# A change to a kernel

A Trainium2 kernel in raw Bass. Each change is traced through the code before it is run; then its result is given, and at the end why.

## The inputs

From the reference program:

~~~python
D_MODEL = 1024
BATCH = 1
SEQ = 256
DEPTH = 2
D_CONV = D_MODEL // 2
D_POOL = D_MODEL // 2
CONV_K = 31
POOL_WINDOWS = (2, 4, 8, 16)
N_POOL_GROUPS = len(POOL_WINDOWS)
POOL_GROUP = D_POOL // N_POOL_GROUPS
POOL_OUT_GROUP = D_MODEL // N_POOL_GROUPS
N_BRANCHES = 2
D_IN = 2 * D_CONV + D_POOL + N_BRANCHES * D_MODEL
N_EXPERT_GROUPS = 4
EXPERTS_PER_GROUP = 8
N_EXPERTS = N_EXPERT_GROUPS * EXPERTS_PER_GROUP
TOP_K = 2
D_EXPERT = D_MODEL // 4
N_MOD = 6
EPS = 1e-6
HEAD_DIM = 64
DIFF_HEADS = 4
DIFF_VDIM = 2 * HEAD_DIM
SB_HEADS = 8
DIFF_WIDTH = DIFF_HEADS * DIFF_VDIM
SB_WIDTH = SB_HEADS * HEAD_DIM
MIX_WIDTH = DIFF_WIDTH + SB_WIDTH
DIFF_QK = DIFF_HEADS * 2 * HEAD_DIM
SB_QK = SB_HEADS * HEAD_DIM
IN_WIDTH = 2 * DIFF_QK + DIFF_WIDTH + 2 * SB_QK + SB_WIDTH
Q_BLOCK = 128
PEER_HEADS = 8
N_KEYS = 128
N_EXPERTS_2 = N_KEYS * N_KEYS
PEER_TOPK = 16
HALF_Q = 128
QUERY_DIM = 2 * HALF_Q
TOKEN_CHUNK = 128
DEEPNORM_ALPHA = (2.0 * DEPTH) ** 0.25
LN_EPS = 1e-5
def setup_inputs(seed=0):
    out = dict(first_inputs(seed))
    for name, value in second_inputs(seed + 1).items():
        if name != "x":
            out[name + "_2"] = value
    return out
def setup_inputs(seed=0):
    import zlib
    import numpy as np
    out = dict(_drawn_inputs(seed))
    spreads = {}
    factors = {'conv_b': 3.312,
     'conv_ln_g': 2.701,
     'conv_ln_b': 4.582,
     'b_conv_out': 3.813,
     'b_router_group': 4.485,
     'b_router_expert': 4.693,
     'subln_g_2': 5.442}
    for name, (base, spread) in spreads.items():
        noise = np.random.default_rng([zlib.crc32(name.encode()), seed]).standard_normal(out[name].shape)
        drawn = base * np.exp(spread * noise) if base else spread * noise
        out[name] = __import__('jax').numpy.asarray(drawn.astype(out[name].dtype))
    for name, factor in factors.items():
        out[name] = (out[name] * factor).astype(out[name].dtype)
    return out
~~~

## The kernel

This version passes the check below. Parts that the changes do not touch are left out, as marked.

~~~python
import math
from contextlib import ExitStack
import concourse.bass as bass
import numpy as np
from concourse import mybir
F32 = mybir.dt.float32
BF16 = mybir.dt.bfloat16
F32R = mybir.dt.float32r
U32 = mybir.dt.uint32
I32 = mybir.dt.int32
ALU = mybir.AluOpType
ACT = mybir.ActivationFunctionType
AX = mybir.AxisListType
P = 128
D = 1024
T = 256
L = 2
KC = D // P
# ... lines 19 to 27 left out
HD = 64
DH, SH = 4, 8
PH, PTOP, NK = 8, 16, 128
# ... lines 31 to 34 left out
SLOTS = 3
TILE = 2048
HALF = TILE // 2
IN_T, POOL_T, CONV_T, OUT_T = 14, 1, 2, 4
J_IN = 0
J_POOL = J_IN + IN_T + 1
J_CONV = J_POOL + POOL_T
J_OUT = (J_IN + IN_T,) + tuple(range(J_CONV + CONV_T, J_CONV + CONV_T + OUT_T - 1))
TILES1 = J_OUT[-1] + 1
MEAN_AT, VAR_AT = 11, 12
IN2_T, WO_T, WQ_T, KEY_T, U_T = 12, 4, 8, 1, NK // 2
QK_T = 8
VALUE_TILES = range(QK_T, IN2_T)
J_WO = IN2_T
J_WQ = J_WO + WO_T
# ... lines 50 to 54 left out
LIN2_T = IN2_T + WO_T + WQ_T
THREE = (1, 3, 5, 7, 9, 11, 12, 13)
PAIR_OF = {j: m for m, j in enumerate(THREE + J_OUT)}
PAIRS1 = len(PAIR_OF)
PAIR_BASE2 = L * PAIRS1
X_BASE2 = 2 * L
# ... lines 61 to 67 left out
BLOCKS = [((3, 0, 128),),
# ... lines 69 to 162 left out
LB = 3
UN_POOL, UN_CONV, UN_OUT, UN_ROUT = 14, 18, 22, 26
UNITS1 = 27
UN_WO, UN_WQ, UN_SC, UN_U = 12, 16, 24, 32
# ... lines 167 to 180 left out
COL2, NCOL2 = columns([("subln_g", 1), ("keep", 1), ("lambda_init", 1), ("ln1_g", KC), ("ln1_b", KC),
                       ("ln2_g", KC), ("ln2_b", KC), ("lam_q", 2 * HD), ("lam_k", 2 * HD)])
COLC, NCOLC = columns([("final_g", KC), ("c", KC)])
def program(nc, w_ada, wstream, w_moe, x_in, params1, params2, consts, inv_count, out):
    ctx = ExitStack()
    with ctx:
        def sb(name, shape, dt=F32):
            return ctx.enter_context(nc.sbuf_tensor(name, shape, dt))
        def sem(name):
            return ctx.enter_context(nc.semaphore(name))
        slot = [sb(f"slot{i}", [P, TILE]) for i in range(SLOTS)]
        w_hi = [sb(f"w_hi{i}", [P, HALF], F32R) for i in range(2)]
        w_lo = [sb(f"w_lo{i}", [P, HALF], F32R) for i in range(2)]
        arena = sb("arena", [P, NK, T])
        xT = sb("xT", [P, KC, T])
        iota = sb("iota", [P, 2 * T])
        ident = sb("ident", [P, P])
        ones = sb("ones", [P, P])
        later = sb("later", [P, P])
        zeros = sb("zeros", [P, P], BF16)
        par1 = sb("par", [P, max(NCOL1, NCOL2 + T)])
        par2 = par1
# ... lines 203 to 213 left out
        rsm = sb("rsm", [P, 16])
# ... lines 215 to 223 left out
        x_hi, x_lo = x_parts[:, 0], x_parts[:, 1]
        act_hi = [x_parts[:, 0, b, :] for b in range(2)]
        act_lo = [x_parts[:, 1, b, :] for b in range(2)]
        def par(t, cols, name):
            a, b = cols[name]
            return t[:, a:b]
# ... lines 230 to 236 left out
        SQ, H = area(0, 8), area(8, 8)
# ... lines 238 to 267 left out
        ALIBI = area(24, 8).rearrange("p (h b) t -> p h b t", h=DH)
        SCO = [area(32 + 2 * i, 2) for i in range(2)]
        EXO = [area(36 + 2 * i, 2) for i in range(2)]
# ... lines 271 to 274 left out
        SW = 384
        ZS, LS, WW = (flat(70 + 12 * i, 12).rearrange("p (g t) -> p g t", g=SH) for i in range(3))
# ... lines 277 to 303 left out
        acc = ctx.enter_context(nc.psum_tensor("acc", [P, 4, 512], F32))
        duo = ctx.enter_context(nc.psum_tensor("duo", [P, 2, 512], F32))
        lin = [ctx.enter_context(nc.psum_tensor(f"lin{i}", [P, 512], F32))[:, :] for i in range(LB - 1)]
# ... lines 307 to 313 left out
        slot_free = [sem(f"slot_free{i}") for i in range(SLOTS)]
        hi_ready = sem("hi_ready")
        split_ready = sem("split_ready")
        act_lo_ready = sem("act_lo_ready")
        hi_used = sem("hi_used")
        half_done = sem("half_done")
# ... lines 320 to 334 left out
        lin_free = sem("lin_free")
# ... lines 336 to 356 left out
        x_hi_ready, x_lo_ready = sem("x_hi_ready"), sem("x_lo_ready")
        alibi_made = sem("alibi_made")
        lam_in, lam_exp = sem("lam_in"), sem("lam_exp")
        sc_done, smax_ready, e_ready = sem("sc_done"), sem("smax_ready"), sem("e_ready")
# ... lines 361 to 364 left out
        sums_done, wl_ready, ww_ready = sem("sums_done"), sem("wl_ready"), sem("ww_ready")
# ... lines 366 to 369 left out
        hot_ready, scaled_hot, applied = sem("hot_ready"), sem("scaled_hot"), sem("applied")
        g_done, gated = sem("g_done"), sem("gated")
# ... lines 372 to 378 stand in the diff
        def ada_range(l):
            return (0 if l == 0 else ADA_GROUPS * l * KC), min(ADA_GROUPS * (l + 1), ADA_GROUPS * L - 1) * KC
        def ada_groups_of(l):
            first, last = ada_range(l)
            return range(first // KC + 1, last // KC + 1)
        block = ctx.enter_context(nc.Block())
        @block.sync
        def _(sp):
# ... lines 387 to 411 left out
            for l in range(L):
                first, last = ada_range(l)
# ... lines 414 to 489 left out
        def _(pe):
# ... lines 491 to 506 left out
            def linear(count, j, rhs, unit, base_unit, chunks=None):
                w = loaded(count, j)
                pe.wait_ge(lin_free, base_unit + unit + 1)
                bank = lin[unit % LB]
# ... lines 511 to 529 left out
            zero_row = zeros[:, 0:1].to_broadcast([P, 512])
            def keep_going(bank, n):
                for _ in range(n):
                    mm(bank, zeros[:, :], zero_row, start=True, stop=True)
            def open_acc():
                for b in range(4):
                    mm(acc[:, b, :], zeros[:, :], zero_row, start=True, stop=False)
            def half_tile(rings, c, j0, pairs, outs, closed, x_low=None, x_first=False, x_high=None, close=None):
                pe.wait_ge(hi_ready, pairs * 2 + c + 1)
                hi, lo = w_hi[c % 2], w_lo[c % 2]
# ... lines 540 to 545 stand in the diff
                            pe.wait_ge(x_high[0], x_high[1] + (i // 2 + 1))
                        add(out_, hi[:, cols_], x[0], start=(closed and i == 0), stop=False)
                if x_low is not None:
                    pe.wait_ge(*x_low)
                for out_, terms in outs:
                    for cols_, x in terms:
                        last = add(out_, hi[:, cols_], x[1], start=False, stop=False)
                last.then_inc(hi_used, 1)
                if c % 2 == 0:
                    pe.wait_ge(split_ready, pairs + c // 2 + 2)
                else:
                    j = j0 + c // 2
                    pe.wait_ge(slot_free[j % SLOTS], rings + j // SLOTS + 2)
# ... lines 559 to 570 stand in the diff
                return slice(k * P, (k + 1) * P), (x_hi[:, k, :], x_lo[:, k, :])
            def ada_part(group, k, tile, closed):
                if k == 0:
# ... lines 574 to 585 left out
            def ada_tiles(first, last):
                for n in range(first, last):
# ... lines 588 to 590 left out
                    if k == KC - 1:
                        mm(ADA_SUM[:, :], zeros[:, :], zero_row, start=False, stop=True).then_inc(ada_summed, 1)
            norm_sum(0, range(KC))
            for k in range(KC):
                if k < KC - 2:
                    pe.wait_ge(first_loaded[k // 2], 32)
                else:
                    pe.wait_ge(first_loaded[k - 3], 16)
# ... lines 599 to 606 stand in the diff
                if l >= 1:
                    norm_sum(2 * l, range(KC))
                    keep_going(acc[:, 0, :], 13)
                def three_pass(j, unit, event=None):
                    pe.wait_ge(lin_free, units + unit + 1)
                    for n in range(2):
                        first = n == 0 and event is not None
                        half_tile(rings, n, j, l * PAIRS1 + PAIR_OF[j],
                                  [(lin[unit % LB][:, n * T:(n + 1) * T], [whole_x(k) for k in range(KC)])], True,
                                  (x_lo_ready, event + 1) if first else None,
                                  x_high=(x_hi_ready, event * (KC // 2)) if first else None)
# ... lines 618 to 632 left out
                for g in range(CC):
                    pe.wait_ge(lin_free, units + UN_POOL + g + 1)
                    bank = lin[(UN_POOL + g) % LB]
# ... lines 636 to 638 left out
                    last.then_inc(slot_free[J_POOL % SLOTS] if g == CC - 1 else part_done, 1)
                pe.wait_ge(cvs_ready, l + 1)
                for j in range(CONV_T):
                    w = loaded(rings, J_CONV + j)[:, :].rearrange("p (k n) -> p k n", k=CC)
                    for half in range(2):
                        u = UN_CONV + 2 * j + half
                        pe.wait_ge(lin_free, units + u + 1)
                        for n in range(2):
                            for k in range(CC):
                                m = (2 * half + n) * P
# ... lines 649 to 682 stand in the diff
                        norm_sum(2 * l + 1, range(2 * j - 2, 2 * j))
                norm_sum(2 * l + 1, range(2 * OUT_T - 2, 2 * OUT_T))
                keep_going(acc[:, 0, :], 13)
                pe.wait_ge(lin_free, units + UN_ROUT + 1)
                rw = par(par1, COL1, "router_w").rearrange("p (k n) -> p k n", k=KC)
# ... lines 688 to 736 left out
                def gate_up(p):
                    pe.wait_ge(act_ready, l * MOE_BLOCKS + p)
                    final = len(BLOCKS[p]) - 1
# ... lines 740 to 761 left out
                def down(p, read=None):
                    pe.wait_ge(act_t_ready, l * MOE_BLOCKS + p + 1)
                    pe.wait_ge(y_lo_ready, l * Y_PARTS + p)
                    final = len(BLOCKS[p]) - 1
# ... lines 766 to 782 left out
                def spread(p, read=None):
                    pe.wait_ge(y_lo_ready, l * Y_PARTS + p + 1)
                    for n in range(KC):
# ... lines 786 to 791 left out
                        if p == MOE_BLOCKS - 1 and n % 2 == 1:
                            mm(acc[:, n // 2, :], zeros[:, :], zero_row, start=False, stop=True).then_inc(moe_done, 1)
# ... lines 794 to 801 left out
                    turn_act(p, down(p - 1))
                spread(MOE_BLOCKS - 2)
# ... lines 804 to 821 stand in the diff
                        if v >= 1:
                            pe.wait_ge(lin_free, units + (QK_T + v + LB))
                        mm(bank[:, :], zeros[:, :], zero_row, start=True, stop=False)
                    outs = [(bank[:, th * T:(th + 1) * T],
                             [(slice(k * T, (k + 1) * T),
                               [x_parts[:, q, 4 * a + k, th * P:(th + 1) * P] for q in range(2)])
                              for k in range(KC // 2)]) for th in range(TH)]
                    half_tile(rings, 2 * (QK_T + v) + a, 0, pairs, outs, False, x_first=True)
                    if a == 1:
                        mm(bank[:, :], zeros[:, :], zero_row, start=False, stop=True).then_inc(values_done, 1)
# ... lines 832 to 838 stand in the diff
                        pe.wait_ge(smax_ready, l * 8 + d - 1)
                    for m in range(2):
                        r = slice(m * HD, (m + 1) * HD)
                        last = mm(acc[:, 2 * (d % 2) + m, 0:(b + 1) * P], DQ[r, h, b * P:(b + 1) * P],
# ... lines 843 to 846 left out
                def sb_scores(hh):
                    if hh >= 2:
                        pe.wait_ge(zs_ready, l * SH + hh - 1)
                    bank, r, c = sb_bank[hh % 2], sb_rows(hh), hh // 2
                    mm(bank[:, 0:T], SKT[r, c, 0:P], SQT[r, c, :], start=True, stop=True)
                    mm(bank[:, T:SW], SKT[r, c, P:T], SQT[r, c, P:T], start=True, stop=True).then_inc(z_done, 1)
                def sb_sums(hh):
                    pe.wait_ge(sp_ready, l * (SH // 2) + (hh // 2 + 1))
# ... lines 855 to 863 stand in the diff
                        for hh in (4 * w4 + 2 * q, 4 * w4 + 2 * q + 1):
                            o, c = sb_bank[w4][sb_rows(hh), :], hh // 2 % 2
                            mm(o[:, c * T:(c + 1) * T], SV[:, 0, hh * HD:(hh + 1) * HD], WW[:, hh, 0:T],
                               start=True, stop=False)
                            last = mm(o[:, c * T + P:(c + 1) * T], SV[:, 1, hh * HD:(hh + 1) * HD],
                                      WW[:, hh, T:SW], start=False, stop=True)
                    last.then_inc(spv_done, 1)
                pe.wait_ge(lin_free, units + QK_T + LB)
# ... lines 872 to 914 left out
                def ln_turn(n):
                    keep_going(stat, 15)
                    for j in range(4):
# ... lines 918 to 924 left out
                        last.then_inc(ln_turned, 1)
                pe.wait_ge(dln_ready, l + 1)
                residual()
                for k in range(KC):
                    if k % 4 == 0:
                        pe.wait_ge(mixt_hi if k == 0 else mixt_split, l + 1 if k == 0 else l * 2 + 2)
                    half_tile(rings, 2 * J_WO + k, 0, pairs,
                              token_outs(lambda th: [x_parts[:, q, k, th * P:(th + 1) * P] for q in range(2)]),
                              False, (mixt_split, l * 2 + 1) if k == 0 else None, x_first=True,
                              close=acc_done if k == KC - 1 else None)
                    if k == 0:
                        pe.wait_ge(wl_ready, l * SH + SH)
# ... lines 937 to 946 stand in the diff
                    th, q = divmod(s, 4)
                    pe.wait_ge(lin_free, units + UN_SC + s + 1)
                    for a in range(4):
                        hp = 4 * q + a
                        last = mm(lin[(UN_SC + s) % LB][:, a * P:(a + 1) * P], QT[:, hp, th * P:(th + 1) * P],
                                  w[:, hp, :], start=True, stop=True)
                    last.then_inc(slot_free[J_KEY % SLOTS] if s == 7 else part_done, 1)
                pairs_u = pairs + LIN2_T
                def u_half(c, i):
                    out_ = lin[(UN_U + c // 2) % LB][:, c % 2 * T:(c % 2 + 1) * T]
# ... lines 957 to 985 left out
                def v_tile(j, i, final=False):
                    for a in range(2):
                        outs = token_outs(lambda th: (act_hi[a][:, th * P:(th + 1) * P],
                                                      act_lo[a][:, th * P:(th + 1) * P]))
                        half_tile(rings + i, 2 * j + a, J_V, pairs_u + i * SLOTS + U_T, outs, False,
                                  (act_lo_ready, l * (2 * U_T) + i * (2 * SLOTS) + (2 * j + a + 1)), x_first=True,
                                  close=acc_done if final and a == 1 else None)
# ... lines 993 to 998 left out
        def _(act):
# ... lines 1000 to 1004 left out
            def high_part(rings, c, j0, pairs, arena_col=None, final=None, before=-1):
                j = j0 + c // 2
                number = pairs * 2
                act.wait_ge(w_loaded[j % SLOTS], (rings + j // SLOTS + 1) * 16)
                act.wait_ge(hi_used, number + c + 1)
                if c % 2 == 0:
                    act.wait_ge(split_ready, pairs + c // 2 + 1)
                else:
                    j_odd = j + before
                    act.wait_ge(slot_free[j_odd % SLOTS], rings + j_odd // SLOTS + 2)
                last = A(w_hi[c % 2][:, :], slot[j % SLOTS][:, (c % 2) * HALF:(c % 2 + 1) * HALF], ACT.Copy)
                if arena_col is not None:
                    act.wait_ge(half_done, number + c + 1)
                    if final is not None:
                        act.wait_ge(gated, final)
                    last = A(act_hi[c % 2].unsqueeze(1), arena[:, bass.ds(arena_col, 1), :], ACT.Copy)
                last.then_inc(hi_ready, 1)
# ... lines 1022 to 1046 left out
            def root_table():
                A(lamb[:, 11:12], ones[:, 0:1], ACT.Sqrt)
            def square(k):
                A(SQ[:, k], xT[:, k], ACT.Square).then_inc(sq_ready, 1)
            def modulated(q, count, made):
                act.wait_ge(mod_made, made)
                shift = mod[:, 3 * q * KC:(3 * q + 1) * KC]
                for k in range(KC):
                    act.wait_ge(scaled_x, count + k + 1)
                    A(H[:, k], H[:, k], ACT.Identity, scale=gain[:, q * KC + k:q * KC + k + 1],
                      bias=shift[:, k:k + 1]).then_inc(h_ready, 1)
# ... lines 1058 to 1076 left out
            for l in range(L):
                units = l * UNITS1
# ... lines 1079 to 1082 left out
                def high_of(j, c):
                    m = PAIR_OF[j]
                    behind = [t for t in PAIR_OF if PAIR_OF[t] == m - 1]
                    high_part(l * (TILES1 // SLOTS), c, j, l * PAIRS1 + m, before=(behind[0] if behind else -1) - j)
                dsts = [UA[:, 0:2], SG[:, 0:2], UA[:, 2:4], SG[:, 2:4], UP[:, 0:2], UP[:, 2:4]]
                dsts += [GA[:, 2 * q:2 * q + 2] for q in range(4)] + [GB[:, 2 * q:2 * q + 2] for q in range(4)]
                for j, dst in enumerate(dsts):
# ... lines 1090 to 1093 left out
                    A(dst, unit1(l, j)[:, :].rearrange("p (c t) -> p c t", c=2), func).then_inc(lin_free, 1)
                    at = ada_range(l)[0] + ADA_STEP * j
                    if at % KC == 0 and j > 0 and at <= ada_range(l)[1]:
                        ada_mods_out(at // KC)
                    if (at + ADA_STEP) % KC == 0 and at + ADA_STEP <= ada_range(l)[1]:
                        ada_rows_out((at + ADA_STEP) // KC)
# ... lines 1100 to 1106 stand in the diff
                            last = A(CVS[:, k], CVN[:, k], ACT.Silu, scale=g[:, k:k + 1], bias=b[:, k:k + 1])
                        last.then_inc(cvs_ready, 1)
                ps = par(par1, COL1, "pool_scale")
                for j in range(4):
                    bank = unit1(l, UN_POOL + j)
                    for n in range(2):
# ... lines 1113 to 1118 stand in the diff
                        high_of(J_OUT[j + 1], 0)
                        high_of(J_OUT[j + 1], 1)
                    act.wait_ge(x_added, l * ADDS1 + j + 1)
                    square(2 * j)
                    act.wait_ge(lin_free, units + UN_OUT + j + 1 + LB)
# ... lines 1124 to 1126 left out
                for i, b in enumerate((0, 2, 1, 3)):
                    act.wait_ge(tok_turned, l * 2 + i // 2 + 1)
                    A(XTOK[0][:, b * 512:(b + 1) * 512], acc[:, b, :], ACT.Copy).then_inc(tok_hi, 1)
# ... lines 1130 to 1138 left out
                def y_high(p):
# ... lines 1140 to 1142 left out
                    if p < MOE_BLOCKS - 1:
                        A(Y_HI[:, :], duo[:, :, :].rearrange("p b n -> p (b n)"), ACT.Identity,
                          scale=slot_w[:, p % 2:p % 2 + 1]).then_inc(y_hi_ready, 1)
                    else:
                        for n in range(2):
                            act.wait_ge(y_done, l * Y_PARTS + p + 1 + n)
                            A(Y_HI[:, n * 512:(n + 1) * 512], duo[:, n, :], ACT.Identity,
                              scale=slot_w[:, p % 2:p % 2 + 1]).then_inc(y_hi_ready, 1)
                for p in range(MOE_BLOCKS):
# ... lines 1152 to 1159 left out
                    A(BACK, TURNED[:, 0:2 * P + 4], ACT.Copy).then_inc(act_t_ready, 1)
# ... lines 1161 to 1168 left out
            high_part(L * (TILES1 // SLOTS), 1, 0, PAIR_BASE2)
            for k in range(KC):
# ... lines 1171 to 1180 stand in the diff
                for j in range(QK_T):
                    high_part(rings, 2 * j + 2, 0, pairs)
                    high_part(rings, 2 * j + 3, 0, pairs)
                    which, half = divmod(j, 2)
                    A((DQ, DK, SQT, SKT)[which][:, 2 * half:2 * half + 2],
                      unit2(l, j)[:, :].rearrange("p (c t) -> p c t", c=2), ACT.Copy).then_inc(lin_free, 1)
                def values_out(v):
                    act.wait_ge(values_done, l * len(VALUE_TILES) + (v + 1))
                    which, half = divmod(v, 2)
                    A((DV, SV)[which][:, :, half * T:(half + 1) * T],
                      lin[1][:, :].rearrange("p (c t) -> p c t", c=2), ACT.Copy).then_inc(lin_free, 1)
                act.wait_ge(lam_in, l + 1)
                A(lamb[:, 2:4], lamb[:, 0:2], ACT.Exp).then_inc(lam_exp, 1)
                def ln_normalized(n, name_g, name_b):
                    act.wait_ge(var_ready, l * 2 + n + 1)
                    A(LN_STD, LN_STD, ACT.Sqrt).then_inc(std_ready, 1)
                    act.wait_ge(ln_scaled, l * 2 + n + 1)
                    for b in range(2):
# ... lines 1199 to 1217 stand in the diff
                def move(d):
                    b, h = divmod(d, DH)
                    act.wait_ge(tr_done, l * 8 + d + 1)
                    A(ATT_T[:, h, 0:b + 1, b * P:(b + 1) * P],
                      lin[0][:, 0:(b + 1) * P].rearrange("p (k q) -> p k q", k=b + 1),
                      ACT.Copy).then_inc(tr_out, 1)
                def sb_decay(hh):
                    act.wait_ge(zs_ready, l * SH + hh + 1)
# ... lines 1226 to 1228 left out
                def sb_log(q):
                    pair = slice(2 * q, 2 * q + 2)
                    A(LS[:, pair], LS[:, pair], ACT.Ln, bias=1.0).then_inc(l1_ready, 1)
                def sb_weights(q):
                    pair = slice(2 * q, 2 * q + 2)
# ... lines 1234 to 1257 left out
                A(DRS, accT[:, 0:4, :], ACT.Ln, scale=1.0 / (2 * HD), bias=EPS_COL).then_inc(dln_ready, 1)
                act.drain()
                A(DRS, DRS, ACT.Exp, scale=-0.5).then_inc(drs_ready, 1)
                for q in range(4):
                    sb_weights(q)
                for w4 in range(2):
# ... lines 1264 to 1270 stand in the diff
                    if j < WQ_T - 1:
                        high_part(rings, 2 * (J_WQ + j) + 2, 0, pairs)
                        high_part(rings, 2 * (J_WQ + j) + 3, 0, pairs)
                    else:
                        high_part(rings, 0, J_U, pairs + LIN2_T)
                    A(QT[:, 2 * j:2 * j + 2], unit2(l, UN_WQ + j)[:, :].rearrange("p (c t) -> p c t", c=2),
                      ACT.Copy).then_inc(lin_free, 1)
                for s in range(8):
                    th, q = divmod(s, 4)
                    A(SC[th][:, 4 * q:4 * q + 4, :],
                      unit2(l, UN_SC + s)[:, :].rearrange("p (a n) -> p a n", a=4),
                      ACT.Copy).then_inc(lin_free, 1)
                pairs = l * PAIRS2 + (PAIR_BASE2 + LIN2_T)
# ... lines 1284 to 1308 left out
                def gelu_parts(t):
                    done = tokens_gated(t)
                    bank = lin[(UN_U + t) % LB][:, :].rearrange("p (c t) -> p c t", c=2)
# ... lines 1312 to 1317 left out
                def scale_group(g):
                    act.wait_ge(hot_ready, l * G4 + (g + 1))
                    for t in range(4):
                        last = A(hot[:, g % HOTS, 0, t, :], hot[:, g % HOTS, 0, t, :], ACT.Identity,
                                 scale=gatesT[:, 4 * g + t:4 * g + t + 1])
# ... lines 1323 to 1331 left out
                with act.Fori(0, U_T // SLOTS) as i:
                    for c in range(2 * SLOTS):
# ... lines 1334 to 1339 stand in the diff
            act.wait_ge(final_ready, 1)
            act.dma_start(out[:, :, :], xT[:, :, :]).then_inc(stored, 16)
            act.wait_ge(stored, 16)
        @block.vector
        def _(dve):
            V = nc.vector
            TT, TS, STT = V.tensor_tensor, V.tensor_scalar, V.scalar_tensor_tensor
# ... lines 1347 to 1377 left out
            for l in range(L):
                units = l * UNITS1
# ... lines 1380 to 1383 left out
                def modulation(layer, a, b, q, name, groups):
                    bias = par(par1, COL1, "b_ada")
# ... lines 1386 to 1400 left out
                def low_of(j, c):
                    low_part(c, j, 2 * (l * PAIRS1 + PAIR_OF[j]))
# ... lines 1403 to 1449 left out
                TT(PLD, PLD, UP, ALU.subtract).then_inc(pooled_ready, 1)
# ... lines 1451 to 1457 left out
                low_of(13, 0)
                low_of(13, 1)
                rstd(l * 3 + 2)
# ... lines 1461 to 1471 stand in the diff
                    if u % 2 == 0:
                        dve.wait_ge(part_done, l * PARTS1 + 4 + u // 2)
                    else:
                        j = J_CONV + u // 2
                        dve.wait_ge(slot_free[j % SLOTS], l * (TILES1 // SLOTS) + j // SLOTS + 2)
                    bank = lin[(UN_CONV + u) % LB]
# ... lines 1478 to 1480 left out
                    last.then_inc(lin_free, 1)
# ... lines 1482 to 1707 left out
                for n in range(KC):
                    if n % 2 == 0:
                        dve.wait_ge(moe_done, l * 4 + n // 2 + 1)
                    STT(xT[:, n], accT[:, n, :], mod[:, 5 * KC + n:5 * KC + n + 1], xT[:, n],
                        ALU.mult, ALU.add).then_inc(x_added, 1)
# ... lines 1713 to 1715 left out
            rstd(L * 3 + 1)
            fg = par(cst, COLC, "final_g")
# ... lines 1718 to 1724 stand in the diff
            def ln_statistics(done, root_value):
                for b in range(4):
                    dve.wait_ge(acc_done, done + (b + 1))
                    V.bn_stats(LN_STATS[:, b, :], acc[:, b, :])
# ... lines 1729 to 1732 left out
                TS(LN_STD, LN_MV[:, :, 1], EPS2, None, ALU.add).then_inc(var_ready, 1)
# ... lines 1734 to 1736 left out
                STT(LN_SHIFT, LN_MV[:, :, 0], -1.0, LN_SCALE, ALU.mult, ALU.mult)
                dve.drain().then_inc(ln_scaled, 1)
# ... lines 1739 to 1757 stand in the diff
                def moved2(u):
                    dve.wait_ge(lin_free, units + u + 1 + LB)
# ... lines 1760 to 1775 left out
                def shifted(d):
                    b, h = divmod(d, DH)
# ... lines 1778 to 1790 stand in the diff
                    a = 4 * (d % 2)
                    dve.wait_ge(e_ready, l * 8 + d + 1)
                    V.reciprocal(rsm[:, a + 2:a + 4], rsm[:, a + 2:a + 4])
# ... lines 1794 to 1799 left out
                    STT(ATT[d % 2][:, 0, 0:kv], EXO[d % 2][:, 1, 0:kv], rsm[:, a + 3:a + 4],
                        EXO[d % 2][:, 0, 0:kv], ALU.mult, ALU.add).then_inc(att_ready, 1)
# ... lines 1802 to 1804 left out
                def sb_softplus(q):
                    pair = slice(2 * q, 2 * q + 2)
# ... lines 1807 to 1833 left out
                V.tensor_copy(x_hi[:, 0:4, :], MIXT[:, 0:4]).then_inc(mixt_hi, 1)
                dve.drain()
                TT(x_lo[:, 0:4, :], MIXT[:, 0:4], x_hi[:, 0:4, :].bitcast(F32), ALU.subtract).then_inc(mixt_split, 1)
                for w4 in range(2):
                    dve.wait_ge(spv_hi, l * 2 + w4 + 1)
                    c = slice(4 + 2 * w4, 6 + 2 * w4)
# ... lines 1840 to 1850 stand in the diff
                    for s in range(n):
                        V.max(topv[:, s, 0:8], vals[:, s, :])
# ... lines 1853 to 1943 left out
                def gated_columns(t):
                    dve.drain()
                    dve.wait_ge(gelu_ready, l * (U_T - C_TAIL // 2) + (t - C_TAIL // 2 + 1))
                    done = tokens_gated(t)
                    if done > 0:
                        a = arena[:, 2 * t:2 * t + 2, 0:done]
                        bank = lin[(UN_U + t) % LB][:, :].rearrange("p (c t) -> p c t", c=2)
# ... lines 1951 to 1968 left out
                with dve.Fori(0, U_T // SLOTS) as i:
                    for c in range(2 * SLOTS):
                        low_part(c, J_V + c // 2, number + i * 6 + 2 * U_T, i * 6 + c)
                for c in range(U_T // SLOTS * 6, 2 * U_T):
# ... lines 1973 to 1979 stand in the diff
    import concourse.bacc as _bacc
    from concourse.bass_utils import run_bass_kernel_spmd as _run
# ... lines 1982 to 2026 left out
    par2 = np.stack([np.concatenate([
# ... lines 2028 to 2053 left out
~~~

## The check

Each version is built for the chip and then run in the instruction-level simulator with its race detector on. The run must end, and the outputs must be finite and agree with the reference within bounds. A version can fail by a data race, a semaphore race, a deadlock, NaN or inf, wrong values, a read of memory that it has not written, or a refusal by the build. The simulator fills memory that was never written with NaN and refuses most reads of bytes that still belong to an earlier tile.

## Change 1, to the kernel above

~~~diff
--- before.py
+++ after.py
@@ -372,7 +372,7 @@
         gelu_ready = sem("gelu_ready")
         acc_done, ln_scaled = sem("acc_done"), sem("ln_scaled")
         near_ready, far_ready = sem("near_ready"), sem("far_ready")
-        ln_turned, x_chunks = sem("ln_turned"), sem("x_chunks")
+        ln_turned, x_hi_odd = sem("ln_turned"), sem("x_hi_odd")
         final_ready, stored = sem("final_ready"), sem("stored")
         def turned_bank(j):
             return lin[j][:, :] if j < LB else acc[:, 0, :]
@@ -540,6 +540,25 @@
                 def add(out_, w, x, start, stop):
                     a, b = (x, w) if x_first else (w, x)
                     return mm(out_, a, b, start=start, stop=stop)
+                if close is not None:
+                    if c % 2 == 0:
+                        pe.wait_ge(split_ready, pairs + c // 2 + 2)
+                    else:
+                        pe.wait_ge(slot_free[(j0 + c // 2) % SLOTS], rings + (j0 + c // 2) // SLOTS + 2)
+                    if x_low is not None:
+                        pe.wait_ge(*x_low)
+                    for out_, terms in outs:
+                        final = out_ is outs[-1][0]
+                        for cols_, x in terms:
+                            add(out_, hi[:, cols_], x[0], start=False, stop=False)
+                            last = add(out_, hi[:, cols_], x[1], start=False, stop=False)
+                            if final:
+                                last.then_inc(hi_used, 1)
+                            last = add(out_, lo[:, cols_], x[0], start=False, stop=False)
+                            if final:
+                                last.then_inc(half_done, 1)
+                        mm(out_, zeros[:, :], zero_row, start=False, stop=True).then_inc(close, 1)
+                    return
                 for out_, terms in outs:
                     for i, (cols_, x) in enumerate(terms):
                         if x_high is not None and i % 2 == 0:
@@ -559,12 +578,28 @@
                 for out_, terms in outs:
                     for i, (cols_, x) in enumerate(terms):
                         last = add(out_, lo[:, cols_], x[0], start=False, stop=(closed and i == len(terms) - 1))
-                    if close is not None:
-                        if out_ is outs[-1][0]:
-                            last.then_inc(half_done, 1)
-                        mm(out_, zeros[:, :], zero_row, start=False, stop=True).then_inc(close, 1)
-                if close is None:
-                    last.then_inc(half_done, 1)
+                last.then_inc(half_done, 1)
+            def first_tile(rings, t, pair, bank, highs, low):
+                outs = [bank[:, n * T:(n + 1) * T] for n in range(2)]
+                def add(n, w, x):
+                    for k in range(KC):
+                        last = mm(outs[n], w[n][:, k * P:(k + 1) * P], x[:, k, :], start=False, stop=False)
+                    return last
+                mm(bank[:, :], zeros[:, :], zero_row, start=True, stop=False)
+                pe.wait_ge(hi_ready, 2 * pair + 2)
+                for k in range(KC):
+                    if k % 2 == 0:
+                        pe.wait_ge(*highs[k // 2])
+                    for n in range(2):
+                        mm(outs[n], w_hi[n][:, k * P:(k + 1) * P], x_hi[:, k, :], start=False, stop=False)
+                pe.wait_ge(split_ready, pair + 2)
+                add(0, w_lo, x_hi)
+                pe.wait_ge(x_lo_ready, low)
+                add(0, w_hi, x_lo).then_inc(hi_used, 1)
+                add(1, w_hi, x_lo).then_inc(hi_used, 1)
+                pe.wait_ge(slot_free[t % SLOTS], rings + t // SLOTS + 2)
+                add(1, w_lo, x_hi).then_inc(half_done, 1)
+                mm(bank[:, :], zeros[:, :], zero_row, start=False, stop=True).then_inc(half_done, 1)
             def gather_bank(k):
                 return acc[:, k % 7, :] if k % 7 < 4 else lin[k % 7 - 4]
             def whole_x(k):
@@ -599,8 +634,11 @@
                 last = ada_part(0, k, FIRST_ADA[k], True)
                 if k in (2, 3):
                     last.then_inc(ada_free[k - 2], 1)
+                if k in (3, 5):
+                    keep_going(acc[:, 0, :], 5 if k == 3 else 2)
             last.then_inc(ada_summed, 1)
             ada_turn(0)
+            keep_going(acc[:, 0, :], 4)
             for l in range(L):
                 rings = l * (TILES1 // SLOTS)
                 units = l * UNITS1
@@ -649,34 +687,12 @@
                                 last = mm(lin[u % LB][:, n * T:(n + 1) * T], w[:, k, m:m + P], CVS[:, k, :],
                                           start=(k == 0), stop=(k == CC - 1))
                         last.then_inc(slot_free[(J_CONV + j) % SLOTS] if half else part_done, 1)
-                def first_out():
-                    pair, event = l * PAIRS1 + PAIR_OF[J_OUT[0]], 2 * l + 1
-                    pe.wait_ge(lin_free, units + UN_OUT + 1)
-                    bank = lin[UN_OUT % LB]
-                    outs = [bank[:, n * T:(n + 1) * T] for n in range(2)]
-                    mm(bank[:, :], zeros[:, :], zero_row, start=True, stop=False)
-                    pe.wait_ge(hi_ready, 2 * pair + 2)
-                    for k in range(KC):
-                        if k % 2 == 0:
-                            pe.wait_ge(x_hi_ready, event * (KC // 2) + k // 2 + 1)
-                        for n in range(2):
-                            mm(outs[n], w_hi[n][:, k * P:(k + 1) * P], x_hi[:, k, :], start=False, stop=False)
-                    pe.wait_ge(split_ready, pair + 2)
-                    pe.wait_ge(slot_free[J_OUT[0] % SLOTS], rings + J_OUT[0] // SLOTS + 2)
-                    for n in range(2):
-                        for k in range(KC):
-                            mm(outs[n], w_lo[n][:, k * P:(k + 1) * P], x_hi[:, k, :], start=False, stop=False)
-                    pe.wait_ge(x_lo_ready, event + 1)
-                    for n in range(2):
-                        for k in range(KC):
-                            last = mm(outs[n], w_hi[n][:, k * P:(k + 1) * P], x_lo[:, k, :], start=False, stop=False)
-                            if (n, k) == (1, 0):
-                                last.then_inc(half_done, 1)
-                        last.then_inc(hi_used, 1)
-                    mm(bank[:, :], zeros[:, :], zero_row, start=False, stop=True).then_inc(half_done, 1)
                 for j in range(OUT_T):
                     if j == 0:
-                        first_out()
+                        pe.wait_ge(lin_free, units + UN_OUT + 1)
+                        event = 2 * l + 1
+                        first_tile(rings, J_OUT[0], l * PAIRS1 + PAIR_OF[J_OUT[0]], lin[UN_OUT % LB],
+                                   [(x_hi_ready, event * (KC // 2) + q + 1) for q in range(KC // 2)], event + 1)
                     else:
                         three_pass(J_OUT[j], UN_OUT + j)
                     if j >= 1:
@@ -804,18 +820,21 @@
                 spread(MOE_BLOCKS - 1, down(MOE_BLOCKS - 1))
             norm_sum(2 * L, range(KC))
             keep_going(acc[:, 0, :], 13)
-            with pe.Fori(0, L) as l:
+            for l in range(L):
                 rings = l * (TILES2 // SLOTS) + L * (TILES1 // SLOTS)
                 units = l * UNITS2 + BASE2
                 stat0 = l * 4 + (L * 4 + 1)
                 pairs = l * PAIRS2 + PAIR_BASE2
-                def split_linear(t, event=None):
+                def split_linear(t):
                     for n in range(2):
-                        first = n == 0 and event is not None
                         half_tile(rings, 2 * t + n, 0, pairs,
-                                  [(lin[t % LB][:, n * T:(n + 1) * T], [whole_x(k) for k in range(KC)])], True,
-                                  (x_lo_ready, X_BASE2 + event + 1) if first else None,
-                                  x_high=(x_hi_ready, (X_BASE2 + event) * (KC // 2)) if first else None)
+                                  [(lin[t % LB][:, n * T:(n + 1) * T], [whole_x(k) for k in range(KC)])], True)
+                def first_linear(t, event):
+                    evens, odds = X_BASE2 * (KC // 2) + 2 * event, 2 * event
+                    pe.wait_ge(*((x_hi_odd, odds + 1) if t % LB == 1 else (x_hi_ready, evens + 1)))
+                    first_tile(rings, t, pairs + t, lin[t % LB],
+                               [(x_hi_ready, evens + 1), (x_hi_odd, odds + 1), (x_hi_ready, evens + 2), (x_hi_odd, odds + 2)],
+                               X_BASE2 + event + 1)
                 def value_half(v, a):
                     bank = lin[1]
                     if a == 0:
@@ -832,7 +851,10 @@
                 pe.wait_ge(alpha_made, 1)
                 for j in range(QK_T):
                     pe.wait_ge(lin_free, units + j + 1)
-                    split_linear(j, l * 2 if j == 0 else None)
+                    if j == 0:
+                        first_linear(j, l * 2)
+                    else:
+                        split_linear(j)
                 def scores(d):
                     b, h = divmod(d, DH)
                     if d >= 2:
@@ -855,9 +877,8 @@
                     if hh >= 2:
                         pe.wait_ge(wl_ready, l * SH + hh - 1)
                     bank = sb_bank[hh % 2]
-                    mm(bank[:, 0:T], later[:, :], LS[:, hh, 0:T], start=True, stop=False)
-                    mm(bank[:, P:T], ones[:, :], LS[:, hh, T:SW], start=False, stop=True)
-                    mm(bank[:, T:SW], later[:, :], LS[:, hh, T:SW], start=True, stop=True).then_inc(sums_done, 1)
+                    mm(bank[:, 0:SW], later[:, :], LS[:, hh, :], start=True, stop=False)
+                    mm(bank[:, P:T], ones[:, :], LS[:, hh, T:SW], start=False, stop=True).then_inc(sums_done, 1)
                 def sb_values(w4):
                     for q in range(2):
                         pe.wait_ge(ww_ready, l * (SH // 2) + (2 * w4 + q + 1))
@@ -937,10 +958,12 @@
                         sb_values(0)
                         sb_values(1)
                 ln_turn(0)
-                pe.wait_ge(x_chunks, l * 8 + (KC + 2))
                 for t in range(J_WQ, J_WQ + WQ_T):
-                    pe.wait_ge(lin_free, units + t + 1)
-                    split_linear(t, l * 2 + 1 if t == J_WQ else None)
+                    if t == J_WQ:
+                        first_linear(t, l * 2 + 1)
+                    else:
+                        pe.wait_ge(lin_free, units + t + 1)
+                        split_linear(t)
                 pe.wait_ge(lin_free, units + UN_SC + LB)
                 w = loaded(rings, J_KEY)[:, :].rearrange("p (s n) -> p s n", s=HP)
                 for s in range(8):
@@ -1100,7 +1123,6 @@
                     if j == VAR_AT:
                         root(l * 4 + 3, DCONV)
                         high_of(J_OUT[0], 0)
-                        high_of(J_OUT[0], 1)
                         act.wait_ge(cvn_ready, l + 1)
                         g, b = par(par1, COL1, "ln_g"), par(par1, COL1, "ln_b")
                         for k in range(CC):
@@ -1113,6 +1135,7 @@
                         last = A(YB[:, 2 * j + n], bank[:, n * T:(n + 1) * T], ACT.Identity,
                                  scale=ps[:, 2 * j + n:2 * j + n + 1])
                     last.then_inc(lin_free, 1)
+                high_of(J_OUT[0], 1)
                 root_table()
                 for j in range(OUT_T):
                     if j + 1 < OUT_T:
@@ -1171,10 +1194,10 @@
                 act.wait_ge(scaled_x, L * 2 * KC + k + 1)
                 last = A(x_hi[:, k, :], H[:, k], ACT.Copy)
                 if k % 2 == 1:
-                    last.then_inc(x_hi_ready, 1)
+                    last.then_inc(x_hi_odd if k % 4 == 3 else x_hi_ready, 1)
             for k in range(KC):
-                A(xT[:, k, :], H[:, k], ACT.Copy).then_inc(x_chunks, 1)
-            with act.Fori(0, L) as l:
+                A(xT[:, k, :], H[:, k], ACT.Copy)
+            for l in range(L):
                 units = l * UNITS2 + BASE2
                 rings = l * (TILES2 // SLOTS) + L * (TILES1 // SLOTS)
                 pairs = l * PAIRS2 + PAIR_BASE2
@@ -1199,19 +1222,18 @@
                         A(ZN[:, 1, b * 512:(b + 1) * 512], acc[:, 2 + b, :], ACT.Identity,
                           scale=LN_SCALE[:, 1:2], bias=LN_SHIFT[:, 1:2]).then_inc(far_ready, 1)
                     g, b = par(par2, COL2, name_g), par(par2, COL2, name_b)
-                    for k in range(KC):
-                        act.wait_ge(ln_turned, l * 8 + (n * 4 + k // 2 + 1))
-                        last = A(xT[:, k, :], turned_bank(k // 2)[:, k % 2 * T:(k % 2 + 1) * T], ACT.Identity,
-                                 scale=g[:, k:k + 1], bias=b[:, k:k + 1])
-                        if k % 2 == 1:
-                            last.then_inc(x_chunks, 1)
-                        elif n == 0:
-                            last.then_inc(lin_free, 1)
+                    for j in (0, 2):
+                        act.wait_ge(ln_turned, l * 8 + (n * 4 + j + 1))
+                        for k in (2 * j, 2 * j + 1):
+                            A(xT[:, k, :], turned_bank(j)[:, k % 2 * T:(k % 2 + 1) * T], ACT.Identity,
+                              scale=g[:, k:k + 1], bias=b[:, k:k + 1])
+                        act.drain()
+                        A(x_hi[:, 2 * j:2 * j + 2, :], xT[:, 2 * j:2 * j + 2, :], ACT.Copy).then_inc(x_hi_ready, 1)
                 def soft(d):
                     b = d // DH
                     act.wait_ge(smax_ready, l * 8 + d + 1)
                     for m in range(2):
-                        last = A(EXO[d % 2][:, m, 0:(b + 1) * P], SCO[d % 2][:, m, 0:(b + 1) * P], ACT.Exp,
+                        last = A(EXO[d % 2][:, m, 0:(b + 1) * P], SCO[d % 2][:, m, 0:(b + 1) * P], ACT.Exp, scale=-1.0,
                                  bias=rsm[:, 4 * (d % 2) + m:4 * (d % 2) + m + 1],
                                  accum_out=rsm[:, 4 * (d % 2) + 2 + m:4 * (d % 2) + 3 + m])
                     last.then_inc(e_ready, 1)
@@ -1264,7 +1286,10 @@
                     act.wait_ge(spv_done, l * 2 + w4 + 1)
                     A(x_hi[:, 4 + 2 * w4:6 + 2 * w4], sb_bank[w4][:, :].rearrange("p (c t) -> p c t", c=2),
                       ACT.Copy).then_inc(spv_hi, 1)
-                for c in range(2 * J_WO + 1, 2 * J_WQ + 2):
+                for c in range(2 * J_WO + 1, 2 * J_WQ):
+                    high_part(rings, c, 0, pairs)
+                root_table()
+                for c in range(2 * J_WQ, 2 * J_WQ + 2):
                     high_part(rings, c, 0, pairs)
                 ln_normalized(0, "ln1_g", "ln1_b")
                 for j in range(WQ_T):
@@ -1334,6 +1359,7 @@
                         high_part(rings + i, c, J_V, pairs + i * 3 + U_T, i * 6 + c, l + 1 if c == 0 else None)
                 for c in range(U_T // SLOTS * 6, 2 * U_T):
                     high_part(rings, c, J_V, pairs + U_T, c)
+                root_table()
                 for c in range(2):
                     high_part(rings + TILES2 // SLOTS, c, 0, pairs + 2 * U_T)
                 ln_normalized(1, "ln2_g", "ln2_b")
@@ -1461,11 +1487,11 @@
                 TT(CVN, CVN, over(RSTD, CC), ALU.mult).then_inc(cvn_ready, 1)
                 modulation(l, 2 * KC, 6 * KC, 1, "ffn_g", ADA_GROUPS * (l + 1))
                 low_of(J_OUT[0], 0)
-                low_of(J_OUT[0], 1)
                 moved(UN_POOL + 3)
                 for u in range(4):
                     c = slice(2 * u, 2 * u + 2)
                     TT(YB[:, c], YB[:, c], GB[:, c], ALU.mult)
+                low_of(J_OUT[0], 1)
                 bo = par(par1, COL1, "b_out")
                 for u in range(4):
                     c = slice(2 * u, 2 * u + 2)
@@ -1718,7 +1744,7 @@
             for k in range(KC):
                 STT(H[:, k], xT[:, k], fg[:, k:k + 1], RSTD[:, 0], ALU.mult, ALU.mult).then_inc(scaled_x, 1)
             for k in range(KC):
-                dve.wait_ge(x_hi_ready, X_BASE2 * (KC // 2) + k // 2 + 1)
+                dve.wait_ge(*((x_hi_odd, k // 4 + 1) if k % 4 >= 2 else (x_hi_ready, X_BASE2 * (KC // 2) + k // 4 + 1)))
                 last = TT(x_lo[:, k, :], H[:, k], x_hi[:, k, :].bitcast(F32), ALU.subtract)
             last.then_inc(x_lo_ready, 1)
             dve.drain().then_inc(layer_end2, 1)
@@ -1739,19 +1765,26 @@
                 for b in range(2):
                     TS(ZN[:, 0, b * 512:(b + 1) * 512], acc[:, b, :], LN_SCALE[:, 0:1], LN_SHIFT[:, 0:1],
                        ALU.mult, ALU.add).then_inc(near_ready, 1)
-            def ln_split(done):
-                def low(j):
-                    c = slice(2 * j, 2 * j + 2)
-                    return TT(x_lo[:, c, :], xT[:, c, :], x_hi[:, c, :].bitcast(F32), ALU.subtract)
+            def ln_split(l, n, name_g, name_b):
+                g, b = par(par2, COL2, name_g), par(par2, COL2, name_b)
+                evens, odds = X_BASE2 * (KC // 2) + 2 * (2 * l + n + 1), 2 * (2 * l + n + 1)
+                for j in (1, 3):
+                    dve.wait_ge(ln_turned, l * 8 + (n * 4 + j + 1))
+                    for k in (2 * j, 2 * j + 1):
+                        TS(xT[:, k, :], turned_bank(j)[:, k % 2 * T:(k % 2 + 1) * T], g[:, k:k + 1], b[:, k:k + 1],
+                           ALU.mult, ALU.add)
+                    dve.drain()
+                    V.tensor_copy(x_hi[:, 2 * j:2 * j + 2, :], xT[:, 2 * j:2 * j + 2, :]).then_inc(x_hi_odd, 1)
+                dve.drain()
                 for j in range(4):
                     c = slice(2 * j, 2 * j + 2)
-                    dve.wait_ge(x_chunks, done + (KC + j + 1))
-                    V.tensor_copy(x_hi[:, c, :], xT[:, c, :]).then_inc(x_hi_ready, 1)
-                    dve.drain()
-                    if j >= 1:
-                        low(j - 1)
-                return low(3)
-            with dve.Fori(0, L) as l:
+                    if j % 2 == 0:
+                        dve.wait_ge(x_hi_ready, evens + j // 2 + 1)
+                    last = TT(x_lo[:, c, :], xT[:, c, :], x_hi[:, c, :].bitcast(F32), ALU.subtract)
+                    if n == 0 and j == 2:
+                        last.then_inc(lin_free, WO_T)
+                return last
+            for l in range(L):
                 units = l * UNITS2 + BASE2
                 stat0 = l * 4 + (L * 4 + 1)
                 root0 = l * 2 + (L * 3 + 1)
@@ -1778,13 +1811,11 @@
                     kv = (b + 1) * P
                     s = SCO[d % 2]
                     dve.wait_ge(sc_done, l * 8 + d + 1)
-                    STT(s[:, :, 0:kv], acc[:, 2 * (d % 2):2 * (d % 2) + 2, 0:kv], HD ** -0.5,
-                        ALIBI[:, h, b, 0:kv].unsqueeze(1).to_broadcast([P, 2, kv]), ALU.mult, ALU.add)
+                    STT(s[:, :, 0:kv], acc[:, 2 * (d % 2):2 * (d % 2) + 2, 0:kv], -HD ** -0.5,
+                        ALIBI[:, h, b, 0:kv].unsqueeze(1).to_broadcast([P, 2, kv]), ALU.mult, ALU.subtract)
                     dve.drain()
                     a = 4 * (d % 2)
-                    V.tensor_reduce(rsm[:, a:a + 2], s[:, :, 0:kv], AX.X, ALU.max)
-                    dve.drain()
-                    TS(rsm[:, a:a + 2], rsm[:, a:a + 2], -1.0, None, ALU.mult).then_inc(smax_ready, 1)
+                    V.tensor_reduce(rsm[:, a:a + 2], s[:, :, 0:kv], AX.X, ALU.min).then_inc(smax_ready, 1)
                 def combined(d):
                     b, h = divmod(d, DH)
                     kv = (b + 1) * P
@@ -1840,11 +1871,11 @@
                     last = TT(x_lo[:, c, :], sb_bank[w4][:, :].rearrange("p (c t) -> p c t", c=2),
                               x_hi[:, c, :].bitcast(F32), ALU.subtract)
                 last.then_inc(mixt_split, 1)
-                for c in range(2 * J_WO + 1, 2 * J_WQ + 2):
+                for c in range(2 * J_WO + 1, 2 * J_WQ + 1):
                     low_part(c, c // 2, number)
                 ln_statistics(l * 8, root0 + 1)
-                ln_split(l * 8).then_inc(x_lo_ready, 1)
-                for c in range(2 * J_WQ + 2, 2 * LIN2_T):
+                ln_split(l, 0, "ln1_g", "ln1_b").then_inc(x_lo_ready, 1)
+                for c in range(2 * J_WQ + 1, 2 * LIN2_T):
                     low_part(c, c // 2, number)
                 number = l * (2 * PAIRS2) + (2 * PAIR_BASE2 + 2 * LIN2_T)
                 def top16(vals, work, n, step, topv, topi):
@@ -1973,7 +2004,7 @@
                     low_part(c, J_V + c // 2, number + 2 * U_T, c)
                 low_part(0, 0, number + 4 * U_T)
                 ln_statistics(l * 8 + 4, root0 + 2)
-                ln_split(l * 8 + 4).then_inc(x_lo_ready, 1)
+                ln_split(l, 1, "ln2_g", "ln2_b").then_inc(x_lo_ready, 1)
                 dve.drain().then_inc(layer_end2, 1)
             dve.drain().then_inc(final_ready, 1)
 def kernel(**inputs):
~~~

### Trace

1. Hunks in order.
- Semaphore `x_chunks` goes and `x_hi_odd` arrives.
- `half_tile` gets an early-return path when `close` is given. It touches `hi_used`, `half_done`, `close`, and the `acc` banks.
- `first_out` becomes `first_tile`, which is reused in the second phase.
- `keep_going(acc[:, 0, :], ...)` is added after ada parts 3 and 5 and after `ada_turn(0)`.
- The three `Fori(0, L)` become Python ranges.
- `first_linear` serves t=0 and t=J_WQ=16.
- `sb_sums` goes from three matmuls to two.
- `high_of(J_OUT[0], 1)` and `low_of(J_OUT[0], 1)` move later. `root_table()` is added twice.
- Phase 2 splits x_hi production: chunk pairs 0 and 2 on ACT, 1 and 3 on DVE. `lin_free` gets one increment of 4 from DVE.
- Softmax scores are negated (min, `scale=-1.0`).
- DVE's `low_part(2*J_WQ+1)` moves behind `ln_split`.

2. Close path. Callers are c=2*12+7=31 and `2*j+1`, both odd, so the `slot_free` branch applies with the same target as before (`rings + j // SLOTS + 2`). Can `hi_used` rise more than once? The increment sits inside `for cols_, x in terms`. `token_outs` is left out, but its argument supplies one hi/lo pair per token half, and `ln_statistics` expects four `acc_done`. A 1024-column half gives 2 token halves × 2 column blocks = 4 outputs with one contraction chunk each, so one increment is consistent. By then every read of `hi` precedes it, and the Trainium skill's tensor engine page says matmuls complete in program order. `half_done` comes after the last `lo` read.

3. Could an early `acc_done` let LN overwrite x parts while banks 1 to 3 still read them? `ln_statistics` waits `done + (b + 1)` for b=0..3 before `var_ready`, and x_hi/x_lo are rewritten only afterwards. Bank 0 may be read while PE writes bank 1, which are different banks.

4. `first_tile` counters. Target 2*pair+2 on `hi_ready` covers both halves; `split_ready` pair+2 equals `pairs + c//2 + 2`. `hi_used` rises after `add(0, w_hi, x_lo)` and after `add(1, w_hi, x_lo)`, each the last read of its half. `half_done` first rises after `add(1, w_lo, x_hi)`, later than w_lo[0]'s last read; the second is on the closing matmul, so a reader of the bank sees a complete sum. The opening zero matmul has start=True over 512 columns, and all others add.

5. Phase 1 order. ACT issues J_OUT[0] half 0 at VAR_AT, then the pool outputs, then half 1. PE's pool needs only `lin_free`; conv needs `cvs_ready`, made at VAR_AT. DVE does low half 0, `moved(UN_POOL+3)`, the YB products, low half 1. Tile 17 (conv, slot 2) waits for tile 14's slot, freed by low half 1. Does that wait on conv? `moved` needs pool unit 17 only, and ACT's half 1 needs tile 13. No cycle forms.

6. x_hi counts in phase 2. Start: k=1,5 increment `x_hi_ready`, to 16+1 and 16+2; k=3,7 increment `x_hi_odd`, to 1 and 2. The list for k//2=0..3 is ready 17, odd 1, ready 18, odd 2, matching. DVE: k=2,3 wait odd 1; k=6,7 wait odd 2; k=0,1 wait 17; k=4,5 wait 18. For l=0, n=0: evens=16+2=18, odds=2. ACT raises 19, 20; DVE raises 3, 4. `first_linear(16, 1)` uses evens 18, odds 2. For l=1, n=1 evens=24 and no PE consumer follows.

7. Bank release at t=16. The `lin_free` wait is gone. 16%3=1, so PE waits `x_hi_odd` odds+1. DVE reads lin[1] for j=1, drains, then copies and increments, so lin[1] is free. ACT may still read lin[2] and DVE acc[0], which are other banks. For t=17 PE waits units+18; the count was units+15 and DVE adds `WO_T`=4, making units+19. That add sits on the j=2 TT, after `x_hi_ready` evens+2, so ACT has finished lin[0] and lin[2]. ACT's next `lin_free` needs tile 16 done, which needs `x_lo_ready`, after DVE's add; the two increments are ordered. At t=0, 0%3=0: PE waits evens+1, ACT's release of lin[0], and all four chunks before tile 1.

8. Is an increment of 4 on a compute instruction legal? The Trainium skill's overview says compute semaphores increment by 1, in contrast to DMA's 16. The printed lines show no other compute increment above 1, and the setup of initial credits is left out. The printed text does not show a build check refusing it, so this remains a residual risk.

9. Moved low half: DVE has low 32 done before the statistics, so `split_ready` for t=16 holds. PE then waits `x_lo_ready` (after `ln_split`) and finally the slot, given by low 33 directly after. ACT's high 33 needs low 31 and `hi_used` of half 31, both available. Nothing in `ln_split` needs tile 16, so there is no deadlock.

10. Removed `x_chunks` waits. Who orders xT? Start copies are ACT's own earlier instructions, followed by many signalled ones (`dln_ready`) before PE's `residual()`. Later, even chunks are covered by `act.drain()` then `x_hi_ready`; odd chunks by DVE drains; PE passes both and `x_lo_ready`. `final_ready` follows DVE's wait on evens+2, so the output DMA sees all chunks. `par` reload waits are left out; `layer_end2` still follows both engines' reads of ln2_g and ln2_b.

11. Within `ln_split`: TS to xT, drain, copy to x_hi, and another drain before the TT reads. TS has one PSUM tensor input and SBUF pointer scalars; legal. x_hi keeps its F32R dtype.

12. Softmax: `-HD ** -0.5` parses as -(0.125), so s = -(score·0.125 + alibi). Its min is -max, used directly as bias; exp(-s - max) equals the old value. The increment moved onto the reduce. `s` is drained first.

13. `sb_sums`: [0:384] = later×LS, start=True; columns 128..255 then add ones×LS[256:384]. All 384 columns hold the old sums and fit a bank.

14. Added `keep_going` in acc[:, 0] during the first ada group. The location of ADA_SUM and the turn output is left out, as is the zeros wait. The same bank is used as filler elsewhere beside `norm_sum`; no printed line places ada sums there. `root_table` writes lamb column 11 from ones; the other printed phase-2 uses written as `lamb` are columns 0 to 3.

15. Unrolling: `rings`, `units`, `pairs` become integers; inner `Fori(i)` still adds i. SP's loop does not depend on the form of the others.

16. Weighing: no printed line yields a race, a cycle or a wrong value. The riskiest access is PE's opening write of lin[1] at t=16 without `lin_free`, closed by `x_hi_odd, odds + 1` behind DVE's drain. Remaining doubts are the unseen ada banks and the increment of 4. The forecast is that it passes.

Verdict before the run: it passes the check (chance of passing: 80 in 100).

### Result

The version passed the check. It also gave the right result on a Trainium2 chip.

## Why change 1 passed

A near version failed with a semaphore race:

~~~text
SemaphoreRace: PE (I-9533) waits for semaphore $141 lin_free >= 71, which can be met by Activation (I-16971) (incremented it to 70), DVE (I-22703) (incremented it to 71) and also by Activation (I-16971) (incremented it to 70), Activation (I-16976) (incremented it to 72): on hardware the wait may pass after either.
~~~

From that version to this one:

~~~diff
--- before.py
+++ after.py
@@ -960,8 +960,8 @@
                 ln_turn(0)
                 for t in range(J_WQ, J_WQ + WQ_T):
-                    pe.wait_ge(lin_free, units + t + 1)
                     if t == J_WQ:
                         first_linear(t, l * 2 + 1)
                     else:
+                        pe.wait_ge(lin_free, units + t + 1)
                         split_linear(t)
                 pe.wait_ge(lin_free, units + UN_SC + LB)
@@ -1226,8 +1226,6 @@
                         act.wait_ge(ln_turned, l * 8 + (n * 4 + j + 1))
                         for k in (2 * j, 2 * j + 1):
-                            last = A(xT[:, k, :], turned_bank(j)[:, k % 2 * T:(k % 2 + 1) * T], ACT.Identity,
-                                     scale=g[:, k:k + 1], bias=b[:, k:k + 1])
-                        if n == 0:
-                            last.then_inc(lin_free, 1)
+                            A(xT[:, k, :], turned_bank(j)[:, k % 2 * T:(k % 2 + 1) * T], ACT.Identity,
+                              scale=g[:, k:k + 1], bias=b[:, k:k + 1])
                         act.drain()
                         A(x_hi[:, 2 * j:2 * j + 2, :], xT[:, 2 * j:2 * j + 2, :], ACT.Copy).then_inc(x_hi_ready, 1)
@@ -1774,8 +1772,6 @@
                     dve.wait_ge(ln_turned, l * 8 + (n * 4 + j + 1))
                     for k in (2 * j, 2 * j + 1):
-                        last = TS(xT[:, k, :], turned_bank(j)[:, k % 2 * T:(k % 2 + 1) * T], g[:, k:k + 1], b[:, k:k + 1],
-                                  ALU.mult, ALU.add)
-                    if n == 0:
-                        last.then_inc(lin_free, 1)
+                        TS(xT[:, k, :], turned_bank(j)[:, k % 2 * T:(k % 2 + 1) * T], g[:, k:k + 1], b[:, k:k + 1],
+                           ALU.mult, ALU.add)
                     dve.drain()
                     V.tensor_copy(x_hi[:, 2 * j:2 * j + 2, :], xT[:, 2 * j:2 * j + 2, :]).then_inc(x_hi_odd, 1)
@@ -1786,4 +1782,6 @@
                         dve.wait_ge(x_hi_ready, evens + j // 2 + 1)
                     last = TT(x_lo[:, c, :], xT[:, c, :], x_hi[:, c, :].bitcast(F32), ALU.subtract)
+                    if n == 0 and j == 2:
+                        last.then_inc(lin_free, WO_T)
                 return last
             for l in range(L):
~~~

The easiest place to break is the hand-back of the turned banks to PE in `ln_split` and `ln_normalized`, because ACT now empties banks 0 and 2 while DVE empties 1 and 3. The near version let each engine raise `lin_free` by itself for n == 0. Its message shows PE waiting for 71, reachable by ACT to 70 then DVE to 71, or by ACT alone to 70 then 72. Such a count does not say which bank is free.

In this version neither evacuation touches `lin_free`. DVE alone adds `WO_T` = 4, on the j == 2 subtract, after `dve.wait_ge(x_hi_ready, evens + j // 2 + 1)` has shown that ACT finished banks 0 and 2. Its own banks 1 and 3 were drained earlier. The count goes from units+15 to units+19 in one ordered step. ACT's next increment needs tile 16, which needs `x_lo_ready`, raised after the add.

Tile 16 may write lin[1] before that add, so its PE wait on `lin_free` is dropped, and the wait on `x_hi_odd` at odds+1 in `first_linear`, which the near version already had, guards the bank. Only DVE raises that during `ln_split`, behind the drain that follows its reads of lin[1]. The deciding rule comes from the message: different mixes of increments that are not ordered with each other must not be able to meet one wait.

The trace in hindsight. The forecast was right. Step 7 decided it: one DVE add of 4, ordered after ACT's evacuations and before its next `lin_free` increment, with `x_hi_odd` guarding lin[1] for tile 16. Recounted: units+15 plus 4 is units+19, above the units+18 that tile 17 needs; 16 % 3 = 1. One clause goes too far: step 5 says that PE's pool needs only `lin_free`, but those matmuls also release the slot of tile `J_POOL`, so they need that tile loaded, and DVE raises `pooled_ready` for the pooled data; the PE lines that would wait for these are left out. DVE raises `pooled_ready` before the moved half, so step 5's conclusion that no cycle forms stands. The result settles step 8's doubt: this increment of 4 on a compute instruction builds, simulates and gave the right result on the chip, although the Trainium skill speaks of increments of 1. Step 2 rested on the left-out `token_outs`, step 14 on the left-out bank of `ADA_SUM`, and step 10 left the parameter reload open; the pass shows no fault there.

To carry over. When the release of several banks is divided between two engines, check that a shared counting semaphore cannot reach the awaited value by different mixes of their increments. One engine should raise it after waiting for the other, or each bank's first writer should wait on a semaphore that only its reader raises.
